# A change to a kernel

A Trainium2 kernel in raw Bass. Each change is traced through the code before it is run; then its result is given, and at the end why.

## The inputs

From the reference program:

~~~python
D_MODEL = 1024
BATCH = 1
SEQ = 512
DEPTH = 2
DEC_BATCH = 8
DEC_SEQ = 1
PAST_LEN = 256
PAGE_SIZE = 128
N_EVEN = (DEPTH + 1) // 2
N_ODD = DEPTH // 2
H_A = 4
DK_A = 64
DV_A = 2 * DK_A
Q_BLOCK = 128
H_B = 4
DK_B = 64
DV_B = 128
MLSTM_CHUNK = 128
GATE_CAP = 15.0
D_RNN = 1280
N_BLK = 5
BW = D_RNN // N_BLK
CONV_W = 4
LRU_C = 8.0
D_FF = -(-8 * D_MODEL // (3 * 256)) * 256
ALPHA = (2.0 * DEPTH) ** 0.25
BETA = (8.0 * DEPTH) ** -0.25
ALIBI_SLOPES = np.array([2.0 ** (-8.0 * (h + 1) / H_A) for h in range(H_A)], np.float32)
EVEN_SIZES = [H_A * 2 * DK_A, H_A * 2 * DK_A, H_A * DV_A, H_B * DK_B, H_B * DK_B, H_B * DV_B, H_B * DV_B, H_B, H_B]
EVEN_SPLITS = np.cumsum(EVEN_SIZES)[:-1].tolist()
P_EVEN = sum(EVEN_SIZES)
D_MIX_EVEN = H_A * DV_A + H_B * DV_B
kernel_name = "hybrid_diffattn_mlstm_rglru_decoder_step"
~~~

The reference program's inputs, by name, type and shape:

~~~text
x_prompt: float32 [1, 512, 1024]
x_sample: float32 [8, 1, 1024]
cache_k: float32 [1, 20, 128, 4, 2, 64]
cache_v: float32 [1, 20, 128, 4, 128]
state_C: float32 [1, 8, 4, 128, 64]
state_n: float32 [1, 8, 4, 64]
state_m: float32 [1, 8, 4]
state_h: float32 [1, 8, 1280]
state_conv: float32 [1, 8, 3, 1280]
page_table: int32 [8, 2]
c_prompt: float32 [1, 1024]
c_sample: float32 [8, 1024]
w_ada: float32 [2, 1024, 6144]
b_ada: float32 [2, 6144]
ln_g: float32 [2, 2, 1024]
ln_b: float32 [2, 2, 1024]
w_in_even: float32 [1, 1024, 3080]
w_out_even: float32 [1, 1024, 1024]
lam: float32 [1, 4, 64]
attn_norm_g: float32 [1, 128]
mlstm_norm_g: float32 [1, 4, 128]
b_i: float32 [1, 4]
b_f: float32 [1, 4]
w_in_odd: float32 [1, 1024, 2560]
w_out_odd: float32 [1, 1280, 1024]
conv_w: float32 [1, 4, 1280]
conv_b: float32 [1, 1280]
w_a: float32 [1, 5, 256, 256]
b_a: float32 [1, 1280]
w_x: float32 [1, 5, 256, 256]
b_x: float32 [1, 1280]
lru_lambda: float32 [1, 1280]
w_ffn_in: float32 [2, 1024, 5632]
w_ffn_out: float32 [2, 2816, 1024]
~~~

## The kernel

This version passes the check below. Parts that the changes do not touch are left out, as marked.

~~~python
from contextlib import ExitStack
import math
import numpy as np
import concourse.bass as bass
from concourse import mybir
F32 = mybir.dt.float32
F32R = mybir.dt.float32r
I32 = mybir.dt.int32
ACT = mybir.ActivationFunctionType
ALU = mybir.AluOpType
AX = mybir.AxisListType
P = 128
D = 1024
KD = D // P
SEQ = 512
NS = 8
HALF = 256
HS = NS // 2
HT = HALF + HS
# ... lines 20 to 25 left out
KF = DFF // P
KH = KF // 2
# ... lines 28 to 30 left out
E_COLS = 3072
# ... lines 32 to 35 left out
NRAW, NSPLIT, NGRP = 4, 2, 4
SLOT = 2048
# ... lines 38 to 42 left out
C_ID, C_ADA, C_MASK, C_DIST, C_SEL, C_COMB, C_SLOPE, C_DROW = 0, 128, 168, 296, 808, 1832, 1896, 1897
# ... lines 44 to 79 left out
    st, use, order = {}, {}, []
# ... lines 81 to 87 left out
        s.c0, s.g0 = stage.c, one.g
        s.chunks = [s.c0 + c for c in range(n)]
# ... lines 90 to 92 left out
        st[name] = s
# ... lines 94 to 156 left out
        for hf in range(2):
# ... lines 158 to 162 left out
        st[name] = Stage(name, 5, k, 256, uses)
        st[name].chunks, st[name].groups = [], []
# ... lines 165 to 172 left out
        st[name].c0, st[name].g0 = st[name].chunks[0], st[name].groups[0][0]
# ... lines 174 to 179 left out
def trunk(nc, a, o):
    st, use, order = plan()
# ... lines 182 to 184 left out
    for s in order:
        for c in s.chunks:
            chunk_stage[c] = s
# ... lines 188 to 194 stand in the diff
    place = {follows[0].c0: "r0", follows[0].c0 + 1: "r1"}
# ... lines 196 to 203 stand in the diff
    def chunk_floats(c):
        s = chunk_stage[c]
        return s.k * s.m
    with ExitStack() as ctx:
        def sb(name, shape, dt=F32):
            return ctx.enter_context(nc.sbuf_tensor(name, shape, dt))
        def sem(name):
            return ctx.enter_context(nc.semaphore(name))
        raw = [sb(f"raw{i}", [P, SLOT]) for i in range(NRAW)]
        split_at = (nc.sbuf_base + 31) // 32 * 32
        whi = [sb(f"whi{i}", [P, SLOT], F32R) for i in range(NSPLIT)]
        wlo = [sb(f"wlo{i}", [P, SLOT], F32R) for i in range(NSPLIT)]
        xT = sb("xT", [P, KD, 2, HT])
        CN0 = (nc.sbuf_base + 31) // 32 * 32
# ... lines 218 to 220 left out
        B9 = sb("B9", [P, 4, KD, 9])
        lnT = sb("lnT", [P, KD, 8])
        lnA = sb("lnA", [P, KD, 8])
        OT = sb("OT", [P, KR, 40])
# ... lines 225 to 233 left out
        sml = sb("sml", [P, 64])
# ... lines 235 to 241 left out
        HTB = 2 * HT * 4
# ... lines 243 to 248 left out
        def at(name, shape, off, dt=F32):
            return nc.alloc_sbuf_tensor_at(name, shape, dt, offset=base + off)
        O_U = 24 * HTB
        O_L = 40 * HTB
# ... lines 253 to 260 stand in the diff
        xtok = at("xtok", [P, 4, D], 0)
        RA, CR = at("RA", [P, D], 16384), at("CR", [P, D], 20480)
        RO = at("RO", [P, DR], 24576)
# ... lines 264 to 267 left out
        def am(name, shape, off, dt=F32):
# ... lines 269 to 324 left out
        stok = slot("stok", [P, 2048], WL1, 0)
        outer_k = [stok[:, i * 512:(i + 1) * 512] for i in range(2)]
# ... lines 327 to 338 stand in the diff
        xc = at("xc", [P, KR, 2, HT], 10 * HTB)
        XL, YL = at("XL", [P, KR, 2, HT], 10 * HTB, F32R), at("YL", [P, KR, 2, HT], 10 * HTB, F32R)
        isb = [at(f"isb{i}", [P, 2, HT], (20 + i) * HTB) for i in range(2)]
# ... lines 342 to 349 left out
        ytok = [at(f"ytok{i}", [P, D], i * 4096) for i in range(4)]
        ysamp = at("ysamp", [P, D], 16384)
        xsm = at("xsm", [P, KD, NS], O_L + 11 * HTB + 512)
# ... lines 353 to 358 stand in the diff
        tables_loaded = sem("tables_loaded")
# ... lines 360 to 364 left out
        d_ready, n_ready, u_ready = sem("centered"), sem("normalized"), sem("u_ready")
        half_filled, sums_filled = sem("half_filled"), sem("sums_filled")
        us_ready, us_hi, us_lo = sem("u_sample_ready"), sem("u_sample_hi"), sem("u_sample_lo")
        kept_n, fin_ready, ty_half = sem("normalized_kept"), sem("final_ready"), sem("tokens_half_turned")
        y_act, y_dve = sem("y_by_act"), sem("y_by_dve")
        uhi_ready, ulo_ready, x_ready = sem("uhi_ready"), sem("ulo_ready"), sem("x_ready")
# ... lines 371 to 373 left out
        h_ready, hhi_ready, hlo_ready = sem("h_ready"), sem("hhi_ready"), sem("hlo_ready")
# ... lines 375 to 389 left out
        stored = sem("stored")
# ... lines 391 to 398 left out
        def ps(g):
            return psum[g % NGRP]
        def flat(c):
            where = place.get(c)
            if where in ("r0", "r1"):
# ... lines 404 to 411 stand in the diff
            s = chunk_stage[c]
            if in_u(c):
                hf = int(place[c][1])
# ... lines 415 to 424 left out
        def wait_filled(eng, g):
            eng.wait_ge(filled, g + 1)
        def free(ins, g):
            ins.then_inc(freed[g % NGRP], 1)
        def chain(eng, s):
            n = [0]
            def link(ins):
                n[0] += 1
                ins.then_inc(s, 1)
                eng.wait_ge(s, n[0])
            return link
        landed = {}
        def settled(eng, s, n=1):
            landed[s] = landed.get(s, 0) + n
            eng.wait_ge(s, landed[s])
# ... lines 440 to 443 left out
        def pT(g):
            return ps(g)[:, :, 0:HT]
# ... lines 446 to 467 left out
        count = {}
        def raw_free(sp, gc, it=None):
            if gc < NRAW:
                return
            old = gc - NRAW
            step = 0 if it is None else it * NRAW
            if is_ada(old):
                t = chunk_stage[old]
                i = t.chunks.index(old)
                d = block_of(t, i)
                if i % 2 == 0:
# ... lines 479 to 484 stand in the diff
        def _(sp):
            def load(s, c, it=None):
                gc = s.chunks[c]
                slot = gc % NRAW
                raw_free(sp, gc, it)
                v = weight_view(s)
                if s.name[:2] == "fi":
                    src = v[bass.ds(c + it * NRAW, 1)].rearrange("a p k g m -> (a p) k g m") if it is not None else v[c]
                    dst = raw[slot][:].rearrange("p (k g m) -> p k g m", k=8, g=2)
                    for g in range(2):
                        sp.dma_start(dst[:, :, g], src[:, :, g]).then_inc(raw_loaded[slot], 16)
# ... lines 496 to 503 left out
            for s in order:
                if s.name == "gate":
# ... lines 506 to 509 left out
                    for g in range(2):
                        sp.dma_start(dst[:, :, g], src[:, :, g]).then_inc(raw_loaded[gc % NRAW], 16)
# ... lines 512 to 514 left out
                if s.name == "oinx":
                    for name, c in MIX:
# ... lines 517 to 521 left out
                        dst = raw[gc % NRAW][:, 0:1024].rearrange("p (g k m) -> p g k m", g=2, m=256)
                        for g, w in enumerate(("w_a", "w_x")):
                            sp.dma_start(dst[:, g], a[w][0, c].rearrange("(k p) m -> p k m", p=P)).then_inc(raw_loaded[gc % NRAW], 16)
# ... lines 525 to 531 stand in the diff
                bodies = 0 if is_ada(s.c0) else (s.n - peel) // NRAW
                if bodies > 1:
# ... lines 534 to 541 left out
                if s.c0 == 0:
                    sp.dma_start(cn[:, C_MASK:], a["consts"][:, C_MASK:]).then_inc(tables_loaded, 16)
# ... lines 544 to 560 left out
        def _(pool):
# ... lines 562 to 710 left out
            def half_sums(r, hf):
                for i in range(2):
# ... lines 713 to 715 left out
                    pool.tensor_tensor(accS[:, hf], accS[:, hf], xT[:, t, hf], ALU.add).then_inc(acc_step, 1)
# ... lines 717 to 720 left out
            def ln_center(r, hf):
                pool.wait_ge(mu_ready, 2 * r + hf + 1)
                for t in range(KD):
# ... lines 724 to 735 stand in the diff
            for r in range(4):
# ... lines 737 to 740 left out
                if r == 1:
# ... lines 742 to 745 left out
                    def low_xc(t):
                        pool.wait_ge(xch, t + 1)
                        pool.tensor_tensor(XL[:, t], xc[:, t], XH[:, t].bitcast(F32), ALU.subtract).then_inc(xcl, 1)
# ... lines 749 to 779 left out
                    store(o["h_prompt"][0], OST[11:12])
# ... lines 781 to 787 stand in the diff
            act.wait_ge(evac, 24)
# ... lines 789 to 800 left out
            nc.scalar.activation(rows[0:4, 0], ps(g)[0:4, :, 0:HT], ACT.Tanh, scale=1.0 / 15.0,
                                 bias=sml[0:4, 8:9]).then_inc(act_q, 1)
# ... lines 803 to 975 left out
        def _(act):
            link = chain(act, act_step)
            def hi(c):
                if c >= n_chunks or is_ada(c):
                    return
                s = chunk_stage[c]
                act.wait_ge(raw_loaded[c % NRAW], 32 * (c // NRAW + 1))
                where = place.get(c)
                if where == "r0":
                    act.wait_ge(mix_lo, 9)
                elif where in ("u0", "bg", "u1"):
                    before = st["oing"] if s.name == "oout" else st["fi" + s.name[2:]]
                    wait_filled(act, chunk_last_use(before.chunks[-1]))
                if in_u(c):
                    for src, high, _ in u_pieces(c, int(where[1])):
                        ins = nc.scalar.activation(high, src, ACT.Identity)
                    ins.then_inc(hi_done, 1)
                    settled(act, hi_done)
                    return
                if where is not None:
                    f = chunk_floats(c)
# ... lines 997 to 1014 stand in the diff
            act.dma_start(NR[0:1], a["attn_norm_g"]).then_inc(c_loaded, 16)
            act.dma_start(NR[1:5], a["mlstm_norm_g"][0]).then_inc(c_loaded, 16)
            act.wait_ge(c_loaded, 80)
            nc.scalar.activation(CR[0:9], CR[0:9], ACT.Silu).then_inc(silu_c, 1)
# ... lines 1019 to 1045 left out
            def ln_mean(r, hf):
                g = use[("ln", r, hf)]
                act.wait_ge(sums_filled, 2 * r + hf + 1)
                nc.scalar.activation(mu[:, hf], ps(g)[:, 0, 0:HT], ACT.Identity).then_inc(mu_ready, 1)
# ... lines 1050 to 1056 left out
            def high_sample(r, hf):
                act.wait_ge(us_ready, 2 * r + hf + 1)
                nc.scalar.activation(UH[:, :, hf, HALF:HT], us[:, hf], ACT.Identity).then_inc(us_hi, 1)
# ... lines 1060 to 1071 stand in the diff
                act.wait_ge(kept_n, 8 * r + t + 1)
                nc.scalar.activation(xT[:, t], xT[:, t], ACT.Identity, scale=lnA[:, t, r:r + 1],
                                     bias=lnA[:, t, 4 + r:5 + r]).then_inc(x_ready, 1)
                settled(act, x_ready)
# ... lines 1076 to 1108 left out
            def outputs():
# ... lines 1110 to 1118 left out
                g = use["tys"]
# ... lines 1120 to 1153 stand in the diff
            nc.scalar.activation(sp8[:, 1], sp8[:, 1], ACT.Exp, scale=-1.0).then_inc(act_q, 1)
# ... lines 1155 to 1159 left out
            nc.scalar.activation(sp8[:, 1], sp8[:, 1], ACT.Ln, bias=1.0).then_inc(act_q, 1)
# ... lines 1161 to 1708 left out
        def _(dve):
            link = chain(dve, dve_step)
            v = nc.vector
            def lo(c):
                if c >= n_chunks or is_ada(c):
                    return
                s = chunk_stage[c]
                w = split_index[c]
                dve.wait_ge(hi_done, w + 1)
                if in_u(c):
                    for src, high, low in u_pieces(c, int(place[c][1])):
                        ins = v.tensor_tensor(low, src, high.bitcast(F32), ALU.subtract)
                    ins.then_inc(lo_done, 1)
                    dve.wait_ge(lo_done, w + 1)
                    return
                if s.name == "gate":
                    src = raw[c % NRAW][:, 0:64].rearrange("p (k g m) -> p k g m", k=8, g=2)
                    vh = flat(c)[0][:, 0:1024].rearrange("p (k g m) -> p k g m", k=8, m=32)[:, :, 0:2, 0:4]
                    vl = flat(c)[1][:, 0:1024].rearrange("p (k g m) -> p k g m", k=8, m=32)[:, :, 0:2, 0:4]
                    ins = v.tensor_tensor(vl, src, vh.bitcast(F32), ALU.subtract)
                else:
                    f = chunk_floats(c)
                    wh, wl_ = flat(c)
# ... lines 1732 to 1737 stand in the diff
            free(v.tensor_scalar(gA[:], ps(g)[:, 0, 96:97], 1.0 - LAM_INIT, None, ALU.mult), g)
            dve.wait_ge(freed[g % NGRP], g // NGRP + 1)
            dve.wait_ge(memset_done, 4)
            def setup_dve():
                for tb in range(4):
                    g = use[("tx", tb)]
                    wait_filled(dve, g)
                    off = (tb % 2) * P
# ... lines 1746 to 1893 left out
            def u_sample(r, hf):
# ... lines 1895 to 1902 left out
                v.tensor_tensor(dst, dst, sb_, ALU.add).then_inc(us_ready, 1)
                settled(dve, us_ready)
            def low_sample(r, hf):
                dve.wait_ge(us_hi, 2 * r + hf + 1)
                v.tensor_tensor(UL[:, :, hf, HALF:HT], us[:, hf], UH[:, :, hf, HALF:HT].bitcast(F32), ALU.subtract).then_inc(us_lo, 1)
                settled(dve, us_lo)
            def gained(r, hf, t):
                gain = G9[:, r + 1, t, 0:1] if r < 3 else lnT[:, t, 3:4]
# ... lines 1911 to 1922 stand in the diff
                for i in range(3):
# ... lines 1924 to 1941 left out
                    low_tokens(r, 0, KD - 1)
                ln_variance(r, 1)
                ln_rstd(r, 1)
                u_sample(r, 1)
                for t in range(KD):
                    gained(r, 1, t)
                    if t == 1 and r < 3:
                        low_sample(r, 1)
                    if t >= 1 and r < 3:
# ... lines 1951 to 1981 stand in the diff
            def conv_history():
# ... lines 1983 to 2398 left out
        def _(pe):
            T = nc.tensor
            def begin(g, it=None, per=0):
                if g >= NGRP:
                    pe.wait_ge(freed[g % NGRP], g // NGRP if it is None else g // NGRP + it * per)
            def done(ins, n=1):
                ins.then_inc(filled, n)
# ... lines 2406 to 2509 left out
            def gemm(name, xh, xl, ready=None, n_ready=0, tail=None, after_first=None, between=None):
                s = st[name]
                r = follows.index(s) if s in follows else None
                if r is None:
                    first_k_ordered(s, xh, xl, ready, n_ready, count=after_first is None, between=between)
                    if after_first is not None:
                        after_first()
                else:
                    first_two_by_halves(s, r)
                c0 = 1 if r is None else 2
                bodies = (s.n - c0) // NRAW
                if bodies > 1:
                    with pe.Fori(0, bodies) as it:
                        for c in range(c0, c0 + NRAW):
                            products(s, c, xh, xl, it)
                    c0 += bodies * NRAW
                for c in range(c0, s.n if tail is None else (s.n * s.uses - 3) // s.uses):
                    products(s, c, xh, xl)
                if tail is not None:
# ... lines 2529 to 2534 stand in the diff
                for k in range(cols):
                    ins = T.transpose(ps(g)[:, 0, off + k * n:off + (k + 1) * n], src[0:n, k * P:(k + 1) * P], ident[0:n, 0:n])
# ... lines 2537 to 2595 left out
            products(st["gate"], 0, UH, UL)
            middle_pe(pe, begin, done, block_products, block_turn)
# ... lines 2598 to 2604 stand in the diff
            for name, b in MIX[2:]:
# ... lines 2606 to 2609 left out
                pe.wait_ge(lo_done, split_index[s.chunks[b]] + 1)
                wh, wl_ = flat(s.chunks[b])
# ... lines 2612 to 2668 left out
    arrays, ins = {}, {}
# ... lines 2670 to 2672 left out
        ins[name] = nc.dram_tensor(f"in_{name}", arr.shape, mybir.dt.from_np(arr.dtype), kind="ExternalInput").ap()
# ... lines 2674 to 2677 left out
~~~

## The check

Each version is built for the chip and then run in the instruction-level simulator with its race detector on. The run must end, and the outputs must be finite and agree with the reference within bounds. A version can fail by a data race, a semaphore race, a deadlock, NaN or inf, wrong values, a read of memory that it has not written, or a refusal by the build. The simulator fills memory that was never written with NaN and refuses most reads of bytes that still belong to an earlier tile.

## Change 1, to the kernel above

~~~diff
--- before.py
+++ after.py
@@ -188,7 +188,9 @@
     n_chunks = len(chunk_stage)
     def is_ada(c):
         return chunk_stage[c].name[:3] == "ada"
-    split_chunks = [c for c in range(n_chunks) if not is_ada(c)]
+    split_seven = [st[f"fi{l}{hf}"].chunks[c] for l in range(2) for hf in range(2) for c in range(2 * (1 - hf), 11)]
+    seven_index = {c: i for i, c in enumerate(split_seven)}
+    split_chunks = [c for c in range(n_chunks) if not is_ada(c) and c not in seven_index]
     split_index = {c: i for i, c in enumerate(split_chunks)}
     follows = [st[n] for n in ("fi00", "oinx", "fi10")]
     ends = [st[n] for n in ("eout", "fo01", "oout", "fo11")]
@@ -196,8 +198,15 @@
     for s in ends[1:]:
         for i, where in enumerate(("u0", "bg", "u1")):
             place[s.c0 + s.n - 3 + i] = where
-    pair_chunks = [c for c in split_chunks if c not in place]
-    pair_index = {c: i for i, c in enumerate(pair_chunks)}
+    slot_of, holder, held = {}, {}, [None, None]
+    turn_of = 0
+    for c in range(n_chunks):
+        if c in seven_index:
+            holder[c], held, turn_of = tuple(held), [c, c], 0
+        elif c in split_index and c not in place:
+            slot_of[c], holder[c] = turn_of, held[turn_of]
+            held[turn_of] = c
+            turn_of = 1 - turn_of
     def chunk_last_use(c):
         s = chunk_stage[c]
         return s.groups[s.chunks.index(c)][-1]
@@ -253,8 +262,8 @@
         accS, accQ = at("accS", [P, 2, HT], O_L), at("accQ", [P, 2, HT], O_L + HTB)
         sqb = [at(f"sqb{i}", [P, 2, HT], O_L + (2 + i) * HTB) for i in range(2)]
         mu, tv = (at(n, [P, 2, HT], O_L + (4 + 2 * i) * HTB) for i, n in enumerate(["mu", "tv"]))
-        rstd = nc.alloc_sbuf_tensor_at("rstd", [P, 2, HT], F32, offset=CN0 + (C_MASK + 1408) * 4)
-        gn = at("gn", [P, KD, HALF], O_L + 7 * HTB)
+        rstd = nc.alloc_sbuf_tensor_at("rstd", [P, 2, HT], F32, offset=CN0 + (C_MASK + 1624) * 4)
+        gn = [at(f"gn{i}", [P, KD, HT], off) for i, off in enumerate((O_L + 7 * HTB, 15 * HTB))]
         us = at("us", [P, 2, KD, HS], O_L + 11 * HTB)
         ub = [at(f"ub{i}", [P, 2, HT], O_L + (9 + i) * HTB) for i in range(2)]
         UH, UL = at("UH", [P, KD, 2, HT], O_U, F32R), at("UL", [P, KD, 2, HT], O_U + 8 * HTB, F32R)
@@ -327,12 +336,22 @@
         MH, ML = at("MH", [P, 8, 2, HT], O_U, F32R), at("ML", [P, 8, 2, HT], O_U + 8 * HTB, F32R)
         mxb = [at(f"mxb{i}", [P, 2, HT], (8 + i) * HTB) for i in range(2)]
         wbh = nc.alloc_sbuf_tensor_at("wbh", [P, 1408], F32R, offset=CN0 + C_MASK * 4)
-        wbl = at("wbl", [P, 1408], O_L + 7 * HTB + 2048, F32R)
+        wbl = at("wbl", [P, 1408], O_L + 8 * HTB, F32R)
         wr = [[at(f"wr{i}{j}", [P, SLOT], off, F32R) for j, off in enumerate(offs)]
               for i, offs in enumerate(((25088, 33280), (4160, 12480)))]
         HH, HL = at("HH", [P, KH, 2, HT], 0, F32R), at("HL", [P, KH, 2, HT], 11 * HTB, F32R)
         silb = [at(f"silb{i}", [P, 2, HT], O_L + (9 + i) * HTB) for i in range(2)]
         hb = [at(f"hb{i}", [P, 2, HT], O_L + (7 + i) * HTB) for i in range(2)]
+        silb0 = [at(f"silb0{i}", [P, 2, HT], (4 + i) * HTB) for i in range(2)]
+        hb0 = [at(f"hb0{i}", [P, 2, HT], (6 + i) * HTB) for i in range(2)]
+        ts = [at(f"ts{i}", [P, 4, HT], off * HTB) for i, off in enumerate((8, 19, 13, 2))]
+        tH = [at("tH0", [P, 4, HT], 22 * HTB, F32R), at("tH1", [P, 4, HT], O_L + 2 * HTB, F32R),
+              nc.alloc_sbuf_tensor_at("tH2", [P, 4, HT], F32R, offset=CN0 + C_MASK * 4)]
+        tL = [at("tL0", [P, 4, HT], O_L, F32R), at("tL1", [P, 4, HT], O_L + 4 * HTB, F32R)]
+        tL2 = [at("tL20", [P, 2, HT], O_L + 6 * HTB, F32R),
+               nc.alloc_sbuf_tensor_at("tL21", [P, 2, HT], F32R, offset=CN0 + C_MASK * 4 + 2 * HTB)]
+        wsum = nc.alloc_sbuf_tensor_at("wsum", [P, 4, P], F32, offset=split_at + 4 * (SLOT + 1536))
+        db = sml[:, 28:32]
         xr = at("xr", [P, KR, 2 * HT], 0)
         rT, qT = at("rT", [P, KR, 2, HT], 0), at("qT", [P, KR, 2, HT], 0)
         YH = at("YH", [P, KR, 2, HT], 0, F32R)
@@ -353,6 +372,10 @@
         psum = [ctx.enter_context(nc.psum_tensor(f"ps{i}", [P, 2, 512], F32)) for i in range(NGRP)]
         raw_loaded = [sem(f"raw_loaded{i}") for i in range(NRAW)]
         hi_done, lo_done = sem("hi_done"), sem("lo_done")
+        seven_hi, seven_lo, wsum_ready = sem("seven_hi"), sem("seven_lo"), sem("weight_sums_ready")
+        product_filled, copied, u3_used, pre_ready = sem("product_filled"), sem("product_copied"), sem("u3_used"), sem("pre_ready")
+        silu_ready = sem("silu_of_sums")
+        gs_ready, t_sum, t_hi, t_lo = sem("gn_samples"), sem("token_sums"), sem("token_sums_hi"), sem("token_sums_lo")
         filled = sem("psum_filled")
         freed = [sem(f"psum_freed{i}") for i in range(NGRP)]
         consts_loaded, x_loaded, small_loaded = sem("consts_loaded"), sem("x_loaded"), sem("small_loaded")
@@ -404,8 +427,43 @@
                 return wr[int(where[1])]
             if where == "bg":
                 return wbh, wbl
-            i = pair_index[c] % 2
+            i = slot_of[c]
             return whi[i], wlo[i]
+        def slot_free(eng, c, slot):
+            before = holder[c] if c in slot_of else holder[c][slot]
+            if before is None:
+                return
+            if before in seven_index and slot == 0:
+                eng.wait_ge(product_filled, 5 * seven_index[before] + 4)
+            else:
+                wait_filled(eng, chunk_last_use(before))
+        def block_free(eng, c, b):
+            before = holder[c][b // 4]
+            if before in seven_index and b < 5:
+                eng.wait_ge(product_filled, 5 * seven_index[before] + b + 1)
+            elif before in seven_index:
+                wait_filled(eng, chunk_last_use(before) - (b == 5))
+            else:
+                slot_free(eng, c, b // 4)
+        def seven_source(c, b):
+            r = raw[c % NRAW][:].rearrange("p (k g m) -> p k g m", k=8, g=2)
+            a11, a12, a21, a22 = r[:, 0:4, 0], r[:, 4:8, 0], r[:, 0:4, 1], r[:, 4:8, 1]
+            return (a11, wsum[:], a11, wsum[:], a21, a12, a22)[b]
+        def seven_block(b):
+            return [x[b // 4][:, (b % 4) * 512:(b % 4 + 1) * 512].rearrange("p (k m) -> p k m", m=P) for x in (whi, wlo)]
+        def token_block(b, k):
+            if b == 1 or b == 2:
+                return tH[b - 1][:, k], tL[b - 1][:, k]
+            if b == 4:
+                return tH[2][:, k], tL2[k // 2][:, k % 2]
+            kk, hf = {0: (k, 0), 3: (4 + k, 1), 5: (4 + k, 0), 6: (k, 1)}[b]
+            return UH[:, kk, hf], UL[:, kk, hf]
+        def gn_of(r, hf):
+            return gn[hf if r in (0, 2) else 0]
+        def ff_buffers(s, c):
+            if s.name[3] == "0" and c < 2:
+                return silb0[c], hb0[c]
+            return silb[c % 2], hb[c % 2]
         def in_u(c):
             return place.get(c) in ("u0", "u1")
         def weights(c):
@@ -479,6 +537,8 @@
                     sp.wait_ge(half_done, d + 1)
                 else:
                     wait_filled(sp, use[("mod", d)])
+            elif old in seven_index:
+                sp.wait_ge(seven_lo, 7 * seven_index[old] + 7)
             else:
                 sp.wait_ge(lo_done, split_index[old] + 1 + step)
         @block.sync
@@ -525,7 +585,7 @@
                     continue
                 turn = s.c0 > 0 and is_ada(s.c0 - 1) != is_ada(s.c0)
                 peel = NRAW + (s.name == "ein") if s.c0 == 0 or turn else 0
-                if is_ada(s.c0) and s.c0 > 0:
+                if is_ada(s.c0) and s.c0 > 0 or s.name[:2] in ("fi", "fo"):
                     peel = s.n
                 for c in range(s.name == "ein", peel):
                     load(s, c)
@@ -724,12 +784,69 @@
                     x = xT[:, t, hf, 0:HALF]
                     pool.tensor_tensor(x, x, mu[:, hf, 0:HALF], ALU.subtract).then_inc(d_ready, 1)
                     settled(pool, d_ready)
-            def ln_keep(r):
+            def weight_sum(n, part):
+                i = seven_index[n]
+                a11, a12, a21, a22 = (seven_source(n, b) for b in (0, 5, 4, 6))
+                if part == 0:
+                    pool.wait_ge(raw_loaded[n % NRAW], 32 * (n // NRAW + 1))
+                    block_free(pool, n, 6)
+                    if i >= 1:
+                        pool.wait_ge(seven_lo, 7 * i - 3)
+                    ins = pool.tensor_tensor(wsum[:], a21, a22, ALU.add)
+                elif part == 1:
+                    ins = pool.tensor_tensor(a21, a11, a21, ALU.subtract)
+                elif part == 2:
+                    pool.wait_ge(seven_lo, 7 * i + 1)
+                    ins = pool.tensor_tensor(a11, wsum[:], a11, ALU.subtract)
+                else:
+                    pool.wait_ge(seven_lo, 7 * i + 2)
+                    ins = pool.tensor_tensor(wsum[:], a12, a11, ALU.subtract)
+                ins.then_inc(wsum_ready, 1)
+                settled(pool, wsum_ready)
+            def gn_samples(r, hf):
+                pool.wait_ge(us_ready, 2 * r + hf + 1)
+                bias = B9[:, r + 1, :, 0:1].broadcast_to([P, KD, HS])
+                pool.tensor_tensor(gn[hf][:, :, HALF:HT], us[:, hf], bias, ALU.subtract).then_inc(gs_ready, 1)
+                settled(pool, gs_ready)
+            def token_sum(r, i):
+                g0, g1 = gn[0][:], gn[1][:]
+                if i == 0:
+                    pool.wait_ge(n_ready, 16 * r + 12)
+                    ins = pool.tensor_tensor(ts[0][:], g1[:, 0:4], g0[:, 0:4], ALU.subtract)
+                elif i == 1:
+                    pool.wait_ge(n_ready, 16 * r + 16)
+                    ins = pool.tensor_tensor(ts[1][:], g1[:, 4:8], ts[0][:], ALU.subtract)
+                elif i == 2:
+                    ins = pool.tensor_tensor(ts[2][:], g1[:, 4:8], g1[:, 0:4], ALU.subtract)
+                else:
+                    ins = pool.tensor_tensor(ts[3][:], g0[:, 4:8], ts[1][:], ALU.subtract)
+                ins.then_inc(t_sum, 1)
+                settled(pool, t_sum)
+            def ffn_sums(r):
+                n0, n1 = st[f"fi{r // 2}0"].chunks, st[f"fi{r // 2}1"].chunks
+                if r == 2:
+                    pool.wait_ge(stored, 16 * stores[0])
+                gn_samples(r, 0)
+                gn_samples(r, 1)
+                link(pool.tensor_tensor(db, B9[:, r + 1, 4:8, 0], B9[:, r + 1, 0:4, 0], ALU.subtract))
+                weight_sum(n0[2], 0)
+                weight_sum(n0[2], 1)
+                token_sum(r, 0)
+                token_sum(r, 1)
+                weight_sum(n0[2], 2)
+                weight_sum(n0[2], 3)
+                token_sum(r, 2)
+                token_sum(r, 3)
                 pool.wait_ge(us_lo, 2 * r + 2)
                 pool.wait_ge(rstd_ready, 2 * r + 2)
                 pool.wait_ge(ulo_ready, 8 + 16 * (r + 1))
                 for t in range(KD):
+                    for part in range(4):
+                        weight_sum(n0[3 + t], part)
                     keep_normalized(t)
+                for n in n1:
+                    for part in range(4):
+                        weight_sum(n, part)
             def keep_normalized(t):
                 pool.tensor_tensor(xT[:, t], xT[:, t], rstd[:], ALU.mult).then_inc(kept_n, 1)
                 settled(pool, kept_n)
@@ -781,7 +898,7 @@
                     store(o["h_sample"][0], OST[12:20])
                     count["rows_stored"] = stores[0]
                 elif r < 3:
-                    ln_keep(r)
+                    ffn_sums(r)
             pool.wait_ge(stored, 16 * stores[0])
         def middle_act(act, link, hi):
             act.wait_ge(tables_loaded, 16)
@@ -997,18 +1114,25 @@
                     nc.scalar.activation(flat(c)[0][:, 0:f], raw[c % NRAW][:, 0:f], ACT.Identity).then_inc(hi_done, 1)
                     settled(act, hi_done)
                     return
-                w = pair_index[c]
-                if w >= NSPLIT:
-                    wait_filled(act, chunk_last_use(pair_chunks[w - NSPLIT]))
+                w = slot_of[c]
+                slot_free(act, c, w)
                 if s.name == "gate":
                     src = raw[c % NRAW][:, 0:64].rearrange("p (k g m) -> p k g m", k=8, g=2)
-                    dst = whi[w % 2][:, 0:1024].rearrange("p (k g m) -> p k g m", k=8, m=32)[:, :, 0:2, 0:4]
+                    dst = whi[w][:, 0:1024].rearrange("p (k g m) -> p k g m", k=8, m=32)[:, :, 0:2, 0:4]
                     ins = nc.scalar.activation(dst, src, ACT.Identity)
                 else:
                     f = chunk_floats(c)
-                    ins = nc.scalar.activation(whi[w % 2][:, 0:f], raw[c % NRAW][:, 0:f], ACT.Identity)
+                    ins = nc.scalar.activation(whi[w][:, 0:f], raw[c % NRAW][:, 0:f], ACT.Identity)
                 ins.then_inc(hi_done, 1)
                 settled(act, hi_done)
+            def hi7(c, b):
+                i = seven_index[c]
+                act.wait_ge(raw_loaded[c % NRAW], 32 * (c // NRAW + 1))
+                block_free(act, c, b)
+                if 1 <= b <= 4:
+                    act.wait_ge(wsum_ready, 4 * i + (1, 3, 4, 2)[b - 1])
+                nc.scalar.activation(seven_block(b)[0], seven_source(c, b), ACT.Identity).then_inc(seven_hi, 1)
+                settled(act, seven_hi)
             act.dma_start(CR[0:1], a["c_prompt"]).then_inc(c_loaded, 16)
             act.dma_start(CR[1:9], a["c_sample"]).then_inc(c_loaded, 16)
             act.dma_start(BR[0:96], a["b_ada"].rearrange("l (r m) -> (l r) m", m=P)).then_inc(c_loaded, 16)
@@ -1060,12 +1184,12 @@
                 settled(act, us_hi)
             def high_tokens(r, hf, t):
                 act.wait_ge(n_ready, 16 * r + 8 * hf + t + 1)
-                nc.scalar.activation(UH[:, t, hf, 0:HALF], gn[:, t], ACT.Identity,
+                nc.scalar.activation(UH[:, t, hf, 0:HALF], gn_of(r, hf)[:, t, 0:HALF], ACT.Identity,
                                      bias=B9[:, r + 1, t, 0:1]).then_inc(uhi_ready, 1)
                 settled(act, uhi_ready)
             def final_tokens(hf, t):
                 act.wait_ge(n_ready, 16 * 3 + 8 * hf + t + 1)
-                nc.scalar.activation(xT[:, t, hf, 0:HALF], gn[:, t], ACT.Identity,
+                nc.scalar.activation(xT[:, t, hf, 0:HALF], gn[0][:, t, 0:HALF], ACT.Identity,
                                      bias=lnT[:, t, 7:8]).then_inc(fin_ready, 1)
                 settled(act, fin_ready)
             def keep(r, t):
@@ -1120,34 +1244,121 @@
                 wait_filled(act, g)
                 nc.scalar.activation(ysamp[0:NS, 512:1024], ps(g)[0:NS, 1], ACT.Identity).then_inc(y_act, 1)
                 settled(act, y_act)
+            def silu_of(s, c, k):
+                g = s.g0 + 2 * c
+                wait_filled(act, g)
+                if k >= 2:
+                    act.wait_ge(h_ready, k - 1)
+                free(nc.scalar.activation(ff_buffers(s, c)[0][:], pT(g), ACT.Silu), g)
+                act.wait_ge(freed[g % NGRP], g // NGRP + 1)
+            def high_h(s, c, k):
+                act.wait_ge(h_ready, k + 1)
+                if k == 22:
+                    act.wait_ge(stored, 16 * count["rows_stored"])
+                nc.scalar.activation(HH[:, c], ff_buffers(s, c)[1][:], ACT.Identity).then_inc(hhi_ready, 1)
+                settled(act, hhi_ready)
+            def token_high(l, i):
+                act.wait_ge(t_sum, 4 * l + i + 1)
+                if i == 0:
+                    ins = nc.scalar.activation(tH[0][:], ts[0][:], ACT.Identity)
+                    ins.then_inc(t_hi, 1)
+                    settled(act, t_hi)
+                elif i == 3:
+                    wait_filled(act, st[f"fi{l}0"].g0 + 3)
+                    ins = nc.scalar.activation(UH[:, 0:4, 1], ts[3][:], ACT.Identity)
+                    ins.then_inc(t_hi, 1)
+                    settled(act, t_hi)
+                else:
+                    for k in range(4):
+                        bias = B9[:, 2 * l + 1, 4 + k, 0:1] if i == 1 else db[:, k:k + 1]
+                        nc.scalar.activation(tH[i][:, k], ts[i][:, k], ACT.Identity, bias=bias).then_inc(t_hi, 1)
+                        settled(act, t_hi)
+            def copy_product(s, c, k, j):
+                i = seven_index[s.chunks[c]]
+                g = s.g0 + 2 * c + 1
+                act.wait_ge(product_filled, 5 * i + j + 1)
+                sil, h = ff_buffers(s, c)
+                if j == 0:
+                    act.wait_ge(h_ready, k - 1)
+                    act.wait_ge(t_sum, 4 * (k // 22) + 4)
+                if j == 1:
+                    act.wait_ge(hlo_ready, k - 1)
+                dst, src = ((sil[:, 0], 0), (h[:, 1], 1), (sil[:, 1], 0))[j]
+                nc.scalar.activation(dst, ps(g)[:, src, 0:HT], ACT.Identity).then_inc(copied, 1)
+                settled(act, copied)
+            def silu_sums(s, c):
+                i = seven_index[s.chunks[c]]
+                act.wait_ge(pre_ready, 2 * i + 2)
+                sil = ff_buffers(s, c)[0]
+                nc.scalar.activation(sil[:], sil[:], ACT.Silu).then_inc(silu_ready, 1)
+                settled(act, silu_ready)
             def ffn(l):
                 for hf in range(2):
                     s = st[f"fi{l}{hf}"]
-                    for c in range(s.n):
-                        k = (2 * l + hf) * KH + c
-                        g = s.g0 + 2 * c
-                        wait_filled(act, g)
-                        if k >= 2:
-                            act.wait_ge(h_ready, k - 1)
-                        ins = nc.scalar.activation(silb[c % 2][:], pT(g), ACT.Silu)
-                        free(ins, g)
-                        act.wait_ge(freed[g % NGRP], g // NGRP + 1)
-                        if c < s.n - 1:
-                            hi(s.c0 + c + 2)
-                        if hf == 0 and 1 <= c <= KD:
-                            keep(2 * l, c - 1)
-                        act.wait_ge(h_ready, k + 1)
-                        if l == 1 and hf == 0 and c == 0:
-                            act.wait_ge(stored, 16 * count["rows_stored"])
-                        nc.scalar.activation(HH[:, c], hb[c % 2][:], ACT.Identity).then_inc(hhi_ready, 1)
-                        settled(act, hhi_ready)
-                    hi(s.c0 + s.n + 1)
+                    k0 = (2 * l + hf) * KH
+                    ch = s.chunks
+                    f0 = s.c0 + s.n
+                    first = 0
+                    if hf == 0:
+                        hi7(ch[2], 0)
+                        silu_of(s, 0, k0)
+                        hi7(ch[2], 1)
+                        token_high(l, 0)
+                        high_h(s, 0, k0)
+                        silu_of(s, 1, k0 + 1)
+                        token_high(l, 1)
+                        hi7(ch[2], 2)
+                        high_h(s, 1, k0 + 1)
+                        hi7(ch[2], 3)
+                        copy_product(s, 2, k0 + 2, 0)
+                        copy_product(s, 2, k0 + 2, 1)
+                        token_high(l, 2)
+                        hi7(ch[2], 4)
+                        copy_product(s, 2, k0 + 2, 2)
+                        hi7(ch[2], 5)
+                        hi7(ch[2], 6)
+                        token_high(l, 3)
+                        for b in range(5):
+                            hi7(ch[3], b)
+                        silu_sums(s, 2)
+                        hi7(ch[3], 5)
+                        hi7(ch[3], 6)
+                        first = 3
+                    for c in range(first, s.n):
+                        k = k0 + c
+                        n = ch[c + 1] if c + 1 < s.n else None
+                        copy_product(s, c, k, 0)
+                        if c > 0:
+                            high_h(s, c - 1, k - 1)
+                        if n is not None:
+                            hi7(n, 0)
+                        copy_product(s, c, k, 1)
+                        if n is not None:
+                            hi7(n, 1)
+                        copy_product(s, c, k, 2)
+                        if n is not None:
+                            for b in range(2, 5):
+                                hi7(n, b)
+                        else:
+                            hi(f0)
+                        silu_sums(s, c)
+                        if n is not None:
+                            hi7(n, 5)
+                        if hf == 0 and 3 <= c < 3 + KD:
+                            keep(2 * l, c - 3)
+                        if n is not None:
+                            hi7(n, 6)
+                    high_h(s, s.n - 1, k0 + s.n - 1)
+                    hi(f0 + 1)
                     s = st[f"fo{l}{hf}"]
                     for c in range(s.n):
                         if hf == 1 and 1 <= c < KD - 2:
                             squares(2 * l + 1, c - 1)
-                        if hf == 0 or c < KD - 2:
+                        if hf == 1 and c < KD - 2 or hf == 0 and c < s.n - 2:
                             hi(s.c0 + c + 2)
+                        elif hf == 0:
+                            for b in range(4 * (c - s.n + 2), 7 if c == s.n - 1 else 4):
+                                hi7(s.c0 + s.n, b)
                 ln_round(2 * l + 1)
             split_u0()
             act.wait_ge(dve_q, 1)
@@ -1732,6 +1943,11 @@
                     ins = v.tensor_tensor(wl_[:, 0:f], raw[c % NRAW][:, 0:f], wh[:, 0:f].bitcast(F32), ALU.subtract)
                 ins.then_inc(lo_done, 1)
                 dve.wait_ge(lo_done, w + 1)
+            def lo7(c, b):
+                high, low = seven_block(b)
+                dve.wait_ge(seven_hi, 7 * seven_index[c] + b + 1)
+                v.tensor_tensor(low, seven_source(c, b), high.bitcast(F32), ALU.subtract).then_inc(seven_lo, 1)
+                settled(dve, seven_lo)
             g = use["tb"]
             wait_filled(dve, g)
             link(v.tensor_copy(bT[:], ps(g)[:, 0, 0:101]))
@@ -1911,12 +2127,12 @@
                 dve.wait_ge(d_ready, 16 * r + 8 * hf + t + 1)
                 if r == 3 and hf == 1:
                     dve.wait_ge(fin_ready, t + 1)
-                v.scalar_tensor_tensor(gn[:, t], xT[:, t, hf, 0:HALF], gain, rstd[:, hf, 0:HALF], ALU.mult,
+                v.scalar_tensor_tensor(gn_of(r, hf)[:, t, 0:HALF], xT[:, t, hf, 0:HALF], gain, rstd[:, hf, 0:HALF], ALU.mult,
                                        ALU.mult).then_inc(n_ready, 1)
                 settled(dve, n_ready)
             def low_tokens(r, hf, t):
                 dve.wait_ge(uhi_ready, 8 + 16 * r + 8 * hf + t + 1)
-                v.scalar_tensor_tensor(UL[:, t, hf, 0:HALF], gn[:, t], B9[:, r + 1, t, 0:1], UH[:, t, hf, 0:HALF].bitcast(F32),
+                v.scalar_tensor_tensor(UL[:, t, hf, 0:HALF], gn_of(r, hf)[:, t, 0:HALF], B9[:, r + 1, t, 0:1], UH[:, t, hf, 0:HALF].bitcast(F32),
                                        ALU.add, ALU.subtract).then_inc(ulo_ready, 1)
                 settled(dve, ulo_ready)
             def ln_round(r):
@@ -1951,31 +2167,132 @@
                         low_tokens(r, 1, t - 1)
                 if r < 3:
                     low_tokens(r, 1, KD - 1)
+            def gated_h(s, c, k):
+                g = s.g0 + 2 * c + 1
+                sil, h = ff_buffers(s, c)
+                wait_filled(dve, g)
+                dve.wait_ge(freed[(g - 1) % NGRP], (g - 1) // NGRP + 1)
+                v.tensor_tensor(h[:], pT(g), sil[:], ALU.mult).then_inc(h_ready, 1)
+                settled(dve, h_ready)
+                free(v.tensor_copy(sml[0:1, 4:5], ps(g)[0:1, 0, 0:1]), g)
+                dve.wait_ge(freed[g % NGRP], g // NGRP + 1)
+            def low_h(s, c, k):
+                dve.wait_ge(hhi_ready, k + 1)
+                v.tensor_tensor(HL[:, c], ff_buffers(s, c)[1][:], HH[:, c].bitcast(F32), ALU.subtract).then_inc(hlo_ready, 1)
+                settled(dve, hlo_ready)
+            def token_low(l, i):
+                if i in (0, 3):
+                    low, high = (tL[0][:], tH[0][:]) if i == 0 else (UL[:, 0:4, 1], UH[:, 0:4, 1])
+                    dve.wait_ge(t_hi, 10 * l + (1 if i == 0 else 10))
+                    v.tensor_tensor(low, ts[i][:], high.bitcast(F32), ALU.subtract).then_inc(t_lo, 1)
+                    settled(dve, t_lo)
+                else:
+                    for k in range(4):
+                        bias = B9[:, 2 * l + 1, 4 + k, 0:1] if i == 1 else db[:, k:k + 1]
+                        high, low = token_block(2 if i == 1 else 4, k)
+                        dve.wait_ge(t_hi, 10 * l + 4 * i - 3 + k + 1)
+                        v.scalar_tensor_tensor(low, ts[i][:, k], bias, high.bitcast(F32), ALU.add, ALU.subtract).then_inc(t_lo, 1)
+                        settled(dve, t_lo)
+            def add12(s, c):
+                i = seven_index[s.chunks[c]]
+                x = ff_buffers(s, c)[0][:, 1]
+                dve.wait_ge(product_filled, 5 * i + 4)
+                dve.wait_ge(copied, 3 * i + 3)
+                v.tensor_tensor(x, ps(s.g0 + 2 * c + 1)[:, 1, 0:HT], x, ALU.add).then_inc(pre_ready, 1)
+                settled(dve, pre_ready)
+            def add22(s, c):
+                i = seven_index[s.chunks[c]]
+                x = ff_buffers(s, c)[1][:, 1]
+                dve.wait_ge(product_filled, 5 * i + 5)
+                v.tensor_tensor(x, ps(s.g0 + 2 * c + 1)[:, 0, 0:HT], x, ALU.add).then_inc(u3_used, 1)
+                settled(dve, u3_used)
+            def add11(s, c):
+                x = ff_buffers(s, c)[0][:, 0]
+                g = s.g0 + 2 * c
+                wait_filled(dve, g)
+                v.tensor_tensor(x, ps(g)[:, 0, 0:HT], x, ALU.add).then_inc(pre_ready, 1)
+                settled(dve, pre_ready)
+                free(v.tensor_copy(sml[0:1, 4:5], ps(g)[0:1, 0, 0:1]), g)
+                dve.wait_ge(freed[g % NGRP], g // NGRP + 1)
+            def gated_sums(s, c, k):
+                i = seven_index[s.chunks[c]]
+                g = s.g0 + 2 * c + 1
+                sil, h = ff_buffers(s, c)
+                dve.wait_ge(silu_ready, i + 1)
+                link(v.tensor_tensor(h[:, 1], h[:, 1], sil[:, 1], ALU.mult))
+                wait_filled(dve, g)
+                free(v.tensor_tensor(h[:, 0], ps(g)[:, 0, 0:HT], sil[:, 0], ALU.mult), g)
+                dve.wait_ge(freed[g % NGRP], g // NGRP + 1)
+                v.memset(sml[:, 5:6], 0.0).then_inc(h_ready, 1)
+                settled(dve, h_ready)
             def ffn(l):
                 for hf in range(2):
                     s = st[f"fi{l}{hf}"]
-                    for c in range(s.n):
-                        k = (2 * l + hf) * KH + c
-                        g = s.g0 + 2 * c + 1
-                        wait_filled(dve, g)
-                        dve.wait_ge(freed[(g - 1) % NGRP], (g - 1) // NGRP + 1)
-                        v.tensor_tensor(hb[c % 2][:], pT(g), silb[c % 2][:], ALU.mult).then_inc(h_ready, 1)
-                        settled(dve, h_ready)
-                        dve.wait_ge(h_ready, k + 1)
-                        free(v.tensor_copy(sml[0:1, 4:5], ps(g)[0:1, 0, 0:1]), g)
-                        dve.wait_ge(freed[g % NGRP], g // NGRP + 1)
-                        if c < s.n - 1:
-                            lo(s.c0 + c + 2)
-                        dve.wait_ge(hhi_ready, k + 1)
-                        v.tensor_tensor(HL[:, c], hb[c % 2][:], HH[:, c].bitcast(F32), ALU.subtract).then_inc(hlo_ready, 1)
-                        settled(dve, hlo_ready)
-                    lo(s.c0 + s.n + 1)
+                    k0 = (2 * l + hf) * KH
+                    ch = s.chunks
+                    f0 = s.c0 + s.n
+                    first = 0
+                    if hf == 0:
+                        lo7(ch[2], 0)
+                        gated_h(s, 0, k0)
+                        lo7(ch[2], 1)
+                        token_low(l, 0)
+                        low_h(s, 0, k0)
+                        gated_h(s, 1, k0 + 1)
+                        token_low(l, 1)
+                        lo7(ch[2], 2)
+                        low_h(s, 1, k0 + 1)
+                        lo7(ch[2], 3)
+                        token_low(l, 2)
+                        lo7(ch[2], 4)
+                        lo7(ch[2], 5)
+                        lo7(ch[2], 6)
+                        token_low(l, 3)
+                        add12(s, 2)
+                        add22(s, 2)
+                        lo7(ch[3], 0)
+                        lo7(ch[3], 1)
+                        add11(s, 2)
+                        for b in range(2, 6):
+                            lo7(ch[3], b)
+                        gated_sums(s, 2, k0 + 2)
+                        lo7(ch[3], 6)
+                        first = 3
+                    for c in range(first, s.n):
+                        k = k0 + c
+                        n = ch[c + 1] if c + 1 < s.n else None
+                        if n is not None:
+                            lo7(n, 0)
+                        if c > 0:
+                            low_h(s, c - 1, k - 1)
+                        if n is not None:
+                            lo7(n, 1)
+                            lo7(n, 2)
+                        add12(s, c)
+                        add22(s, c)
+                        if n is not None:
+                            lo7(n, 3)
+                            lo7(n, 4)
+                        else:
+                            lo(f0)
+                        add11(s, c)
+                        if n is not None:
+                            lo7(n, 5)
+                        gated_sums(s, c, k)
+                        if n is not None:
+                            lo7(n, 6)
+                    low_h(s, s.n - 1, k0 + s.n - 1)
+                    lo(f0 + 1)
                     if l == 0 and hf == 1:
                         conv_history()
                     s = st[f"fo{l}{hf}"]
                     for c in range(s.n if hf == 0 else s.n - 3):
                         residual(2 * l + 1, c, s.g0 + c, hf == 1)
-                        lo(s.c0 + c + 2)
+                        if hf == 1 or c < s.n - 2:
+                            lo(s.c0 + c + 2)
+                        else:
+                            for b in range(4 * (c - s.n + 2), 7 if c == s.n - 1 else 4):
+                                lo7(s.c0 + s.n, b)
                 ln_round(2 * l + 1)
             def per_tile(col, n=NS):
                 return OT[:, :, col:col + 1].broadcast_to([P, KR, n])
@@ -2529,6 +2846,49 @@
                     if s.uses == 2:
                         products(s, s.n - 2, xh, xl, tiles=1)
                     last_three(s, xh, xl, tail)
+            def seven_products(s, c, it=None, tokens_new=None):
+                i = seven_index[s.chunks[c]]
+                def later(per):
+                    return 0 if it is None else it * per
+                ga, gb_ = s.g0 + 2 * c, s.g0 + 2 * c + 1
+                for b in range(7):
+                    if b == 0:
+                        begin(gb_, it, 1)
+                    if b == 5:
+                        begin(ga, it, 1)
+                    if b in (2, 3, 4):
+                        pe.wait_ge(copied, 3 * i + b - 1 + later(6))
+                    if b == 6:
+                        pe.wait_ge(u3_used, i + 1 + later(2))
+                    pe.wait_ge(seven_lo, 7 * i + b + 1 + later(14))
+                    if tokens_new is not None and b in (1, 6):
+                        pe.wait_ge(t_lo, 10 * tokens_new + (1 if b == 1 else 10))
+                    out = ps(ga)[:, 0, 0:HT] if b == 5 else ps(gb_)[:, int(b in (1, 3)), 0:HT]
+                    wh, wl_ = seven_block(b)
+                    for k in range(4):
+                        if tokens_new is not None and b in (2, 4):
+                            pe.wait_ge(t_lo, 10 * tokens_new + 2 * b - 3 + k + 1)
+                        xh, xl = token_block(b, k)
+                        for wt, x in ((wh, xh), (wh, xl), (wl_, xh)):
+                            ins = T.matmul(out, wt[:, k], x, start=(b in (0, 1, 5) and k == 0 and wt is wh and x is xh),
+                                           stop=(k == 3 and wt is wl_), skip_group_check=True)
+                    if b < 5:
+                        ins.then_inc(product_filled, 1)
+                    else:
+                        done(ins)
+            def ffn_in(l, hf):
+                s = st[f"fi{l}{hf}"]
+                c0 = 0
+                if hf == 0:
+                    first_two_by_halves(s, 2 * l)
+                    seven_products(s, 2, tokens_new=l)
+                    c0 = 3
+                bodies = (s.n - c0) // 2
+                with pe.Fori(0, bodies) as it:
+                    for c in range(c0, c0 + 2):
+                        seven_products(s, c, it)
+                for c in range(c0 + 2 * bodies, s.n):
+                    seven_products(s, c)
             pe.wait_ge(consts_loaded, 16)
             pe.wait_ge(memset_done, 4)
             def rows_to_cols(g, src, n, cols, off=0):
@@ -2598,7 +2958,7 @@
             gemm("eout", MH, ML, mix_lo, 0, tail=0)
             def ffn(l):
                 for hf in range(2):
-                    gemm(f"fi{l}{hf}", UH, UL, ulo_ready, 16 * (2 * l + 1))
+                    ffn_in(l, hf)
                     gemm(f"fo{l}{hf}", HH, HL, hlo_ready, (2 * l + hf) * KH, tail=2 * l + 1 if hf else None)
             ffn(0)
             first_two_by_halves(st["oinx"], 1)
~~~

### Trace

1. Hunks in order:
 - Indexing: `split_seven`, `seven_index`, `slot_of`, `holder` replace `pair_index`.
 - Memory: `rstd` moves to C_MASK+1624; `gn` becomes two [P, KD, HT] tensors at O_L+7·HTB and 15·HTB; `wbl` moves to O_L+8·HTB. New are `silb0`, `hb0`, `ts`, `tH`, `tL`, `tL2`, `wsum`, `db`.
 - Semaphores: `seven_hi`, `seven_lo`, `wsum_ready`, `product_filled`, `copied`, `u3_used`, `pre_ready`, `silu_ready`, `gs_ready`, `t_sum`, `t_hi`, `t_lo`.
 - Helpers: `slot_free`, `block_free`, `seven_source`, `token_block`, `gn_of`, `ff_buffers`.
 - SP: raw release by `seven_lo`, no loop for fi/fo loads.
 - Pool: `ln_keep` becomes `ffn_sums`.
 - ACT: `hi` by slot, `hi7`, `token_high`, `copy_product`, `silu_sums`, new `ffn`.
 - DVE: `lo7`, `token_low`, `add12/22/11`, `gated_sums`, new `ffn`; `gained` and `low_tokens` use `gn_of`.
 - PE: `seven_products`, `ffn_in`.

2. Is the seven-product algebra right? The stationary blocks are a11, S1=a21+a22, S2=S1-a11, S4=a12-S2, S3=a11-a21, a12, a22. The `token_block` values are B11, T1=B12-B11, T2=B22-T1, B22, T3=B22-B12, B21 and B21-T2. Block 0 and block 2 give U2 in bank 0, block 4 gives U3, block 6 gives C21. Bank 1 takes P5, then P5+P3. `add12` forms U2+P5+P3, `add22` forms U3+P5, `add11` forms P1+P2. Biases: T1 and B21-T2 cancel, T2 keeps B9[4+k], T3 takes `db`. All agree.

3. Are the in-place weight sums ordered? Part 2 overwrites a11 after `seven_lo` 7i+1, which is block 0's low part. Part 3 overwrites `wsum` after 7i+2. The next chunk's part 0 waits 7i-3 = 7(i-1)+4, the previous block 3. ACT's reads precede DVE's through `seven_hi`. Closed.

4. `wsum` sits at floats 1536..2047 of `whi[1]`, a block that seven-block chunks never fill (block 6 ends at 1536). A plain chunk held there is awaited by `block_free(pool, n, 6)`. The next plain tenant passes `slot_free`, which waits for the last filled group. No overlap is left open.

5. PE counts: l=0, hf=0 has chunks 3..10, four bodies of two chunks; hf=1 has five bodies and chunk 10 left over. Each body adds 6 to `copied`, 14 to `seven_lo`, 2 to `u3_used`, and one free to each of the four groups. `copied` 3i+1, 3i+2, 3i+3 gate blocks 2, 3, 4. These match `later(6)`, `later(14)`, `later(2)` and `begin(..., it, 1)`.

6. PSUM banks: block 1 writes bank 1 while ACT copies bank 0; block 2 waits for that copy and writes bank 0 while ACT reads bank 1; block 3 waits for the second copy; block 4 waits for the third. `add12` reads bank 1 after product 4, which no later block writes. Block 6 waits for `u3_used`. `start` is set only on blocks 0, 1 and 5, each first in its bank; the Trainium skill's PSUM page says that a matmul without the first flag adds where the bit is set, so blocks 2, 3, 4, 6 add. Sound.

7. Buffer reuse between halves: k=10 and k=11 both use `silb[0]`. `high_h` of k=10 has waited for `h_ready` 11 on ACT, and the fo stage consumed all of HL before fi01's products. Nothing fails there.

8. Now the new places, in bytes from `base`. HT = 260, so HTB = 2·260·4 = 2080. `gn1` is 8·260·4 = 8320 bytes at 15·2080 = 31200, hence 31200..39520.

9. What else lives there in round 0? `wr` is unchanged: `((25088, 33280), (4160, 12480))`, each tile 8192 bytes. Thus `wr[0]` high is 25088..33280, `wr[0]` low 33280..41472, `wr[1]` high 4160..12352, `wr[1]` low 12480..20672. All use the same `at`. `place` still maps fi00 chunk 0 to "r0" and chunk 1 to "r1", and `flat` returns `wr[int(where[1])]`. `split_chunks` still contains both.

10. Are those weights live when `gn1` is written? The chunks are split before the ffn (its first split is `ch[2]`). PE reads them in `first_two_by_halves(s, 2 * l)`, whose body is left out; its name, and the old `low_tokens`/`ulo_ready` order, say half 0 then half 1. In `ln_round(0)` DVE runs `gained(0, 1, t)` for t = 0..7, now writing `gn_of(0, 1)` = `gn[1]`. Slice t covers 31200 + 1040t onward: t=0 and 1 fall wholly in `wr[0]` high, t=2 spans into its low tile, t=3..7 lie in low.

11. Could a wait place these writes after PE's last read of chunk 0? `gained` waits `d_ready` only (`fin_ready` is for r=3). `d_ready` comes from Pool after `mu_ready`, the statistics, not after chunk 0's products. Nor could such a wait exist: half 1's products of chunk 0 need the tokens derived from this very `gn[1]` through `high_tokens` and `low_tokens`. So the writes precede those reads, and some of half 0's reads of `wr[0]` are unordered against them.

12. Would the old version have had this? The old `gn` lay at O_L+7·HTB = 97760, clear of `wr`. The old HH[:, 0:2] ended at 4160 and HL[:, 0] ended at 24960, just under 25088, which confirms that the region is deliberately kept clear.

13. More overlaps of the same kind: `ts[0]` at 16640..20800 meets `wr[1]` low; Pool writes it after `n_ready` 12, with chunk 1 not done. `silb0[0]` at 8320..10400 meets `wr[1]` high; `silu_of(s, 0)` waits only for chunk 0's group. `ts[2]` at 27040 is safer, since part 3's `seven_lo` wait follows `gated_h(s, 0)`.

14. `rstd` now reaches float 168+1624+520 = 2312 of the constants area; the declaration of `cn` is left out, so nothing is concluded. On `db` in `sml[:, 28:32]` nothing is concluded either, since other uses of `sml` are left out.

15. Weighing: some of PE's half-0 matmuls read `wr[0]` while DVE writes `gn[1]` into the same bytes, with no semaphore between. The half-1 products would then also use destroyed weights and give wrong numbers, but the unordered pair is met earlier by the race detector. The forecast is a data race in round 0 of fi00. Some residual doubt lies in the unseen body of `first_two_by_halves`.

Verdict before the run: it fails with a data race (chance of passing: 7 in 100).

### Result

The version failed with a data race.

~~~text
RaceCondition: Single-core race (core 0)
WRITE(gn1_61) without proper synchronization with prior op READ(wr00_133) which is PE instruction #2984, but this WRITE is only synchronized with PE instructions through #2973.
Prior Instruction I-13756 :  PE Matmult out=[dt.float32@ps2_set:[[1024, 128], [1, 260]]] in=[dt.float32r@UL_66_set+2600:[[4160, 128], [1, 260]], dt.float32r@wr00_133_set+1408:[[2048, 128], [1, 128]]] start_tensor_calc=False stop_tensor_calc=False tile_size=(128, 128) tile_position=(0, 0) 
Current Instruction I-7609 : DVE TensorScalarPtr wait:S[centered]>=9 out=[dt.float32@gn1_61_set:[[2080, 128], [1, 256]]] in=[dt.float32@xT_set+260:[[4160, 128], [1, 256]], dt.float32@G9_set+72:[[288, 128], [1, 1]], dt.float32@rstd_59_set+260:[[520, 128], [1, 256]]] op0=AluOpType.mult reverse0=False op1=AluOpType.mult reverse1=False apply_transpose=False is_tensor_scalar_addr=False is_scalar_tensor_tensor=True is_tensor_tensor_scan=False negate_second_output=False  update:S[normalized]++1
~~~

## Trying a fix

Steps 10 and 11 found it: DVE's WRITE of `gn1_61`, synchronized through PE #2973, meets PE #2984 reading `wr00_133`. Ending eout's weights there, and keeping fi00's first two chunks in the pair slots, as fi10 does, also clears step 13's `ts` and `silb0`.

~~~diff
--- before.py
+++ after.py
@@ -195,5 +195,5 @@
     follows = [st[n] for n in ("fi00", "oinx", "fi10")]
     ends = [st[n] for n in ("eout", "fo01", "oout", "fo11")]
-    place = {follows[0].c0: "r0", follows[0].c0 + 1: "r1"}
+    place = {ends[0].chunks[-2]: "r0", ends[0].chunks[-1]: "r1"}
     for s in ends[1:]:
         for i, where in enumerate(("u0", "bg", "u1")):
@@ -1100,4 +1100,5 @@
                 where = place.get(c)
                 if where == "r0":
+                    wait_filled(act, chunk_last_use(st["eout"].chunks[-4]))
                     act.wait_ge(mix_lo, 9)
                 elif where in ("u0", "bg", "u1"):
~~~

The half-1 statistics need every eout product, so `gn[1]`, `ts` and `silb0` come after the last read of `wr`. fi00's chunks then stand as fi10's do, and `holder` makes `hi7` and `weight_sum` wait for them. The added wait is the one that eout's third-last slot tenant had before. Risks: `wr` is filled somewhat earlier, the left-out eout code may not take weights by `flat`, and a second fault may have been hidden. Chance of passing: 66 in 100.

The patched version deadlocked.

~~~text
DeadlockException: Deadlock detected!
simulate(): machine quiescent with 7 timeline(s) still parked — deadlock:
  Core 0: PL waits for PE, PE waits for ACT, ACT waits for PL.
  The program has branches, so an instruction said to be still to come may never run.
  Core 0: PL is stuck at I-1453 (EventSemaphore, just before kernel.py:795): psum_filled (Sem118) is 215 and must be >= 217. PE I-14149 (Matmult, kernel.py:2874) would add 1, but comes 26 instructions after I-14118, where PE is stuck; 107 more instructions would add to it.
  Core 0: PE is stuck at I-14118 (RegisterAlu, just before kernel.py:2874): product_copied (Sem110) is 5 and must be >= 6. ACT I-3320 (Activation, kernel.py:1288) would add 1, but comes 2 instructions after I-3317, where ACT is stuck; 114 more instructions would add to it.
[cut]
~~~

### A second try, on top of the first

The first fault is gone; one that it hid now shows. Pool waits at `block_free(pool, n, 6)` for `psum_filled` 217, counting fi00 chunk 3's block 6. PE, before that chunk's block 4, waits for `product_copied` 6. By the code's order ACT stands in `hi7(n, 1)` for chunk 4, just ahead of that copy, waiting for `wsum_ready`, which Pool's part 0 must raise: a ring. The message is cut after PE. The change waits for bytes that it does not need: `wsum` is floats 1536..2047 of `whi[1]`, and a seven-product chunk's blocks end at 1536. After such a chunk, `seven_lo` at 7i-3 already covers the last reads of `wsum`. The wait is due only where a plain chunk held the slot, and that case is kept.

~~~diff
--- before.py
+++ after.py
@@ -790,5 +790,6 @@
                 if part == 0:
                     pool.wait_ge(raw_loaded[n % NRAW], 32 * (n // NRAW + 1))
-                    block_free(pool, n, 6)
+                    if holder[n][1] not in seven_index:
+                        block_free(pool, n, 6)
                     if i >= 1:
                         pool.wait_ge(seven_lo, 7 * i - 3)
~~~

Part 0 for chunk 4 then needs chunk 3's first four low parts, made one iteration earlier, so `hi7(n, 1)` and the third copy proceed. Pool's later parts wait only for low parts 1 and 2 of their own chunk. At the first chunk of fi01 the plain tenant is still awaited, and no product of fo00 needs that sum. The risk is a further hidden fault in later halves, in round 2 or in the outputs' bounds. Chance of passing: 66 in 100.

The patched version passed the check.

The pass confirms that no race or deadlock is left in the simulator; it was not run on a chip. No run dropped the first try's added `wait_filled`, so its need is unproven, and that try relied on left-out `eout` lines. "the one that eout's third-last slot tenant had before" is false: `hi` of the second-last chunk made that wait. Given up: chunk 2's first splits and sums now wait for fi00's first chunks.

## Why change 1 failed

Two rules decide the case. Overlapping accesses on two engines, at least one of them a write, need an order; this one is the message's, and the Trainium skill's page "Trainium Architecture — The Big Picture" also calls unsynchronised concurrent access to one memory a real hazard. Before the change, `gn` and `wr` had disjoint bytes.

A chip would be harmed. Half 1's products of chunk 0 need tokens made from `gn[1]`, so some of the weights in `wr[0]` are already overwritten when they are read (not run).

The second rule: a wait must not depend on work that its own engine, through others, has yet to allow. It comes from the deadlock report. Before the change Pool made no weight sums, so `ln_keep` had no wait for a slot that could close such a ring.

The trace in hindsight. The forecast was right about the first failure. Steps 8 to 11 decided it: the byte ranges of `gn[1]` against `wr[0]`, then the missing and impossible wait.

Step 10 is false in one detail: "t=2 spans into its low tile". Slice t=2 starts at 31200 + 2080 = 33280, exactly where the low tile begins, so it lies wholly in low.

The order inside `first_two_by_halves` was inferred from left-out lines; the message confirms only that a half-0 read is involved.

Step 13 omitted `ts[1]`, 39520 to 43680 against `wr[0]` low ending at 41472, `ts[3]`, 4160 to 8320 in `wr[1]` high, `silb0[1]`, 10400 to 12480 against `wr[1]` high ending at 12352, and `hb0[0]` and `hb0[1]`, 12480 to 16640 in `wr[1]` low. In the patched version these still lie over `wr`, but `wr` then holds `eout`'s last chunks, already used up.

Step 4 looked at `block_free(pool, n, 6)` only for overlap and considered only a plain chunk in the slot. It did not follow the wait where a seven-product chunk holds it, which is the deadlock that the race hid.

The patched version keeps `rstd` and `db` where the change put them, which settles step 14 for the simulator only.

To carry over. When a change places a new buffer at a fixed offset, list in bytes every other tensor placed over that range, weights parked there included, and find what orders the buffer's first write after their last use, and their next write after the buffer's last use. If that last use itself depends on the new buffer, no wait can help: the two contents need disjoint bytes, as the patch gives them by parking other weights in `wr`, or the dependence must go. For each new wait, follow every kind of earlier tenant it may name, and check that no engine it depends on is waiting in turn for work that the waiter does only after this wait.
